# A change to a kernel

A Trainium2 kernel in raw Bass. Each change is traced through the code before it is run; then its result is given, and at the end why.

## The inputs

From the reference program:

~~~python
D_MODEL = 1024
BATCH = 1
SEQ = 512
DEPTH = 1
HEAD_DIM = D_MODEL // 16
RET_HEADS = 8
NSA_HEADS = 8
NSA_KV_GROUPS = 2
HEADS_PER_GROUP = NSA_HEADS // NSA_KV_GROUPS
RET_WIDTH = RET_HEADS * HEAD_DIM
NSA_WIDTH = NSA_HEADS * HEAD_DIM
MIX_WIDTH = RET_WIDTH + NSA_WIDTH
KV_WIDTH = NSA_KV_GROUPS * HEAD_DIM
RET_CHUNK = 128
RET_ROPE_BASE = 10000.0
NSA_ROPE_BASE = 500000.0
ROPE_DIM = HEAD_DIM // 4
CMP_BLOCK = 32
CMP_STRIDE = 16
CMP_HIDDEN = 256
SLC_BLOCK = 64
SLC_TOPK = 16
WINDOW = 512
NSA_QBLK = 64
NEG = -1e30
BIG = 1e9
EPS = 1e-6
SPLITS = (RET_WIDTH, RET_WIDTH, RET_WIDTH, RET_WIDTH, NSA_WIDTH, 6 * KV_WIDTH, 3 * NSA_HEADS, NSA_WIDTH)
PROJ_WIDTH = sum(SPLITS)
MLA_HEADS = 8
QK_NOPE = 64
QK_ROPE = 32
QK_HEAD = QK_NOPE + QK_ROPE
V_HEAD = 64
Q_LORA = 256
KV_LORA = 128
ROPE_THETA = 10000.0
Q_BLOCK = 128
RWKV_HEADS = 8
RWKV_HEAD = 64
RWKV_DIM = RWKV_HEADS * RWKV_HEAD
DECAY_LORA = 64
AAA_LORA = 64
GATE_LORA = 128
GN_EPS = 64e-5
PEER_HEADS = 8
TOPK = 16
def setup_inputs(seed=0):
    out = dict(first_inputs(seed))
    for name, value in second_inputs(seed + 1).items():
        if name != "x":
            out[name + "_2"] = value
    return out
def setup_inputs(seed=0):
    import zlib
    import numpy as np
    out = dict(_drawn_inputs(seed))
    spreads = {}
    factors = {'g_post': 3.475,
     'cmp_pe_k': 8.0,
     'cmp_w1_k': 3.345,
     'cmp_w2_k': 3.394,
     'cmp_pe_v': 8.0,
     'norm_mix_2': 5.172,
     'q_a_norm_2': 64.0,
     'w_uq_2': 19.383,
     'kv_a_norm_2': 64.0,
     'q_norm_2': 64.0,
     'k_norm_2': 64.0,
     'w_decay_up_2': 64.0,
     'w_aaa_up_2': 3.54,
     'aaa_base_2': 5.076,
     'k_k_2': 64.0,
     'k_a_2': 7.406,
     'r_k_2': 4.053,
     'ln_x_w_2': 64.0,
     'ln_x_b_2': 200.0,
     'norm_ffn_2': 37.6,
     'w_ukv_2': 4.844,
     'w_o_mla_2': 4.837,
     'decay_base_2': 8.0,
     'w_query_2': 8.0,
     'sub_keys1_2': 8.0,
     'sub_keys2_2': 8.0,
     'expert_down_2': 8.0,
     'expert_up_2': 8.0}
    for name, (base, spread) in spreads.items():
        noise = np.random.default_rng([zlib.crc32(name.encode()), seed]).standard_normal(out[name].shape)
        drawn = base * np.exp(spread * noise) if base else spread * noise
        out[name] = __import__('jax').numpy.asarray(drawn.astype(out[name].dtype))
    for name, factor in factors.items():
        out[name] = (out[name] * factor).astype(out[name].dtype)
    return out
~~~

## The kernel

This version passes the check below. Parts that the changes do not touch are left out, as marked.

~~~python
from contextlib import ExitStack
from dataclasses import dataclass
import numpy as np
import concourse.bass as bass
from concourse import mybir
F32 = mybir.dt.float32
F32R = mybir.dt.float32r
BF16 = mybir.dt.bfloat16
I32 = mybir.dt.int32
U32 = mybir.dt.uint32
ALU = mybir.AluOpType
ACT = mybir.ActivationFunctionType
AXX = mybir.AxisListType.X
ADD, SUB, MUL, MAX, MIN, EQ, POW = (ALU.add, ALU.subtract, ALU.mult, ALU.max, ALU.min, ALU.is_equal, ALU.pow)
P = 128
NT = 4
D = 1024
NJ = 8
H = 8
# ... lines 20 to 24 left out
NE_ = 24
# ... lines 26 to 76 left out
    def then_inc(self, sem, n):
        return self
# ... lines 79 to 84 left out
    def up(self, *key):
        self.n += self.step
        self.values[key] = self.n
        return self.sem, self.step
# ... lines 89 to 92 left out
    def now(self):
        return (self, self.n)
    def end(self):
        return (self, None)
# ... lines 97 to 100 left out
    def wait_ge(self, *values):
        for v in values:
            if v is None:
                continue
            s, n = v
            n = s.total if n is None else n
            if self.e is not None and self.seen.get(id(s), 0) < n:
                self.seen[id(s)] = n
                self.e.wait_ge(s.sem, n)
    def mark(self, name):
        self.marks[name] = [s.now() for s in self.sigs]
    def at(self, name):
        return self.marks.get(name, ()) if Eng.counting else self.marks[name]
# ... lines 114 to 124 left out
    def take(self, *key, at=None):
        if self.order is not None:
            prev = self.before.get(key)
        else:
            if at is None:
                at = self.turns[self.n] if self.turns else self.n % len(self.views)
                self.n += 1
            assert key not in self.used, key
            self.used.add(key)
            self.of[key] = at
            prev = self.held.get(at)
            self.held[at] = key
        if prev is None:
            return ()
        return self.back.get(prev, ()) if Eng.counting else self.back[prev]
    def __call__(self, *key):
        return self.views[self.of.get(key, 0) if Eng.counting else self.of[key]]
    def give(self, key, *values):
        self.back[key] = values
class Space:
    def __init__(self, ap, base, size):
        self.ap, self.at, self.end = ap, base, base + size
    def get(self, *shape):
        n = int(np.prod(shape))
        assert self.at + n <= self.end, (self.at, n, self.end)
        v = self.ap[:, self.at:self.at + n]
        self.at += n
        if len(shape) == 1:
            return v
        names = "abcd"[:len(shape)]
        return v.rearrange(f"p ({' '.join(names)}) -> p {' '.join(names)}",
                           **{names[k]: shape[k] for k in range(len(shape))})
# ... lines 157 to 160 left out
def tt(E, out_, a, b, op):
    return E.e.tensor_tensor(out_, a, b, op) if E.e else SKIP
def ts(E, out_, a, s1, s2, op0, op1=None):
    if not E.e:
        return SKIP
    return E.e.tensor_scalar(out_, a, s1, s2, op0, op1) if op1 is not None else E.e.tensor_scalar(out_, a, s1, None, op0)
def stt(E, out_, a, s, b, op0, op1):
    return E.e.scalar_tensor_tensor(out=out_, in0=a, scalar=s, in1=b, op0=op0, op1=op1) if E.e else SKIP
def red(E, out_, a, op, negate=None):
    return E.e.tensor_reduce(out_, a, AXX, op, negate=negate) if E.e else SKIP
def act(E, out_, a, f, **kw):
    return E.e.activation(out_, a, f, **kw) if E.e else SKIP
def cps(E, out_, a):
    return E.e.activation(out_, a, ACT.Copy) if E.e else SKIP
def cp(E, out_, a):
    return E.e.tensor_copy(out_, a) if E.e else SKIP
# ... lines 177 to 181 left out
    return E.e.matmul(out_, l, r, start=start, stop=stop) if E.e else SKIP
def dma(E, out_, in_):
    return E.e.dma_start(out_, in_) if E.e else SKIP
# ... lines 185 to 191 left out
    for _ in range(n):
        next(stream, None)
def drain(stream):
    for _ in stream:
        pass
def tr(E, out_, in_, ident):
    n = in_.shape[0]
    return E.e.transpose(out_, in_, ident[0:n, 0:n]) if E.e else SKIP
# ... lines 200 to 205 left out
def build(nc, A, out):
# ... lines 207 to 209 left out
    with ctx:
        T, V, S, G, Q = [Eng() for _ in range(5)]
# ... lines 212 to 216 left out
        def arrival(name):
            return Sig(ctx.enter_context(nc.semaphore(name)), 16)
# ... lines 219 to 228 left out
        nlow = 19816
        nph = alln - nlow
        hT_at, wslot_at, hi_at = 728, 7528, alln - 3 * 4096
        a_at, m_at = nlow + 8192, nlow + 16384
# ... lines 233 to 237 left out
        def rview(at, *shape):
            return Space(rpiece[at][:, :], 0, int(np.prod(shape))).get(*shape)
        root = Space(low[:, :], 0, nlow)
        cst = root.get(NCST)
        C = {}
# ... lines 243 to 246 left out
        ident = C["ident"]
# ... lines 248 to 250 left out
        hT = root.get(NJ, 512)
        gt1_2 = root.get(D)
        gt2_2 = root.get(D)
        colm = root.get(64)
# ... lines 255 to 261 left out
        whole = phase.rest()
        assert root.at == nlow
        hTl = rview(hT_at, NJ, 512)
        wlo = [rview(wslot_at + 4096 * i, 4096) for i in range(NW)]
        hTh = rview(hi_at, NJ, 512)
        whi = [rview(hi_at + 4096 * (i + 1), 4096) for i in range(2)]
        banks = [ctx.enter_context(nc.psum_tensor(f"ps{i}", [P, 512], F32))[:, :] for i in range(8)]
        ps, po = Slots(banks[0:6]), Slots(banks[6:8])
# ... lines 270 to 286 left out
        pem, dvem = steps(T, "pe_mod"), steps(V, "dve_mod")
        ct, cch = phase.get(32), phase.get(8)
        end = Space(high[:, :], nph - 1248, 1248)
        gcols = end.get(24 + 8 + 48 + 8 + 8)
        b1c, gp1, b2c, gp2, gp3 = (gcols[:, 0:24], gcols[:, 24:32], gcols[:, 32:80], gcols[:, 80:88], gcols[:, 88:96])
        posi = phase.get(16)
        pos = phase.get(16)
        G1 = phase.get(D)
# ... lines 295 to 304 left out
        MOD = [("col", "w_ada", w, 0, half, 8 * w) for w in range(2) for half in range(2)]
# ... lines 306 to 319 left out
        def q_mod(m):
            _, src, w, _, half, _ = MOD[m]
# ... lines 322 to 361 left out
        def v_mod_close(m):
            kind, _, _, _, half, to = MOD[m]
# ... lines 364 to 372 left out
        def v_finish_cols(base, bcol, bat, gp, dve, key):
            sh, sc = colm[:, base:base + 8], colm[:, base + 8:base + 16]
            V.wait_ge(dvem.now(), d_cols.end())
            tt(V, sh, sh, bcol[:, bat:bat + 8], ADD).then_inc(*dve.up("sh", key))
            tt(V, sc, sc, bcol[:, bat + 8:bat + 16], ADD).then_inc(*dve.up("sc", key))
            V.wait_ge(dve("sc", key))
            stt(V, sc, sc, 1.0, gp, ADD, MUL).then_inc(*dve.up("cols", key))
        def s_norm(t, x, xh, ss, sa, sg, *ready):
            S.wait_ge(*ready)
            act(S, xh[:, t, :], x[:, t, :], ACT.Square, accum_out=ss[:, t:t + 1]).then_inc(*sa.up("sq", t))
            if t % 2 == 0:
                S.wait_ge(sg("rms", t), sa("sq", t))
                act(S, xh[:, t, :], x[:, t, :], ACT.Copy, scale=ss[:, 4 + t:5 + t]).then_inc(*sa.up("xh", t))
        def v_norm(t, x, xh, ss, sa, sv, sg):
            r = ss[:, 4 + t:5 + t]
            V.wait_ge(sa("sq", t))
            ts(V, r, ss[:, t:t + 1], 1.0 / D, 1e-6, MUL, ADD).then_inc(*sv.up("ms", t))
            if t % 2:
                V.wait_ge(sg("rms", t))
                ts(V, xh[:, t, :], x[:, t, :], r, None, MUL).then_inc(*sv.up("xh", t))
        def g_norm(t, ss, sv, sg):
# ... lines 394 to 399 stand in the diff
                T.wait_ge(*ps.take("hT", st, j))
                b = ps("hT", st, j)
                for t in range(NT):
                    i = tr(T, b[:, t * P:(t + 1) * P], xh[:, t, j * P:(j + 1) * P], ident)
                i.then_inc(*sp.up("hT", j))
# ... lines 405 to 419 stand in the diff
                             (b2c, "b_ada_2_c"), (gp2, "norm_mix_2"), (gp3, "norm_ffn_2")):
                dma(Q, dst, A[src]).then_inc(*d_cols.up())
# ... lines 422 to 425 left out
        def act_start():
            S.wait_ge(d_cols.end())
            act(S, ct[:, 16:32], ct[:, 0:16], ACT.Tanh, scale=0.5).then_inc(*act0.up("tanh"))
# ... lines 429 to 435 left out
                cps(S, hT[:, j, :], ps("hT", 0, j)).then_inc(*act0.up("raw", j))
# ... lines 437 to 536 left out
        pe1, dve1, act1, pool1 = four("mix1")
        d_c1, d_cw = arrival("c1"), arrival("cmpw")
        ph = phase.rest()
# ... lines 540 to 548 left out
        mix = ph.get(NT, D)
# ... lines 550 to 567 left out
        st = ph.get(64)
# ... lines 569 to 578 left out
        def tok(t):
            return slice(t * P, (t + 1) * P)
# ... lines 581 to 621 left out
        def g_rope_part(sg, tm, key, x, n, half, cosa, sina, *ready, parts=P):
            u = tm(*key)[0:parts, 0:n * 4 * half].rearrange("p (a n h) -> p a n h", a=4, n=n)
            c_, s_ = bx(cosa, 1, (parts, n, half)), bx(sina, 1, (parts, n, half))
            x1, x2 = x[:, :, 0:half], x[:, :, half:2 * half]
# ... lines 626 to 674 left out
        def pe_ret(t):
            for e in range(2):
                T.wait_ge(act1("turn", "rq", t), act1("turn", "rk", t), *ps.take("rs", t, e))
                rows, b = slice(64 * e, 64 * e + 64), ps("rs", t, e)
# ... lines 679 to 766 left out
        def s_kv(t):
# ... lines 768 to 771 left out
            for kind in range(3):
                src = a[:, kind * 128:(kind + 1) * 128].rearrange("p (g d) -> p g d", g=2)
# ... lines 774 to 777 left out
            src = b[:, 0:128].rearrange("p (g d) -> p g d", g=2)
# ... lines 779 to 902 left out
        pe2, dve2, act2, pool2 = four("nsa")
        d_g1b, d_xt, d_xs1 = arrival("g1b"), arrival("xt"), arrival("xs1")
# ... lines 905 to 917 left out
        sm = a1.get(2, 64)
        att = a1.get(2, 512)
        au = a1.get(2, 512)
        G1b = kc2[0].rearrange("p a b -> p (a b)")[:, 0:D]
        xt = a1.get(NT, D)
# ... lines 923 to 949 left out
        def v_compress(late):
            V.wait_ge(d_cw.end())
            for x in range(2):
                for g in range(2):
                    for aa in range(2):
                        src = kc2[x][:, g, 1 + 16 * aa:1 + 16 * aa + 512].rearrange(
# ... lines 956 to 990 left out
        class Attn:
# ... lines 992 to 997 left out
                b = ps("S", self.sp, i)
# ... lines 999 to 1020 left out
                red(V, it.nmx, ps("S", self.sp, i)[:, 0:n], MAX, negate=True).then_inc(*self.sv.up("max", i))
# ... lines 1022 to 1024 left out
            def s_feed(self, i):
# ... lines 1026 to 1030 left out
                act(S, self.ring[i % 3][0][:, 0:n], ps("S", self.sp, i)[:, 0:n], ACT.Exp, bias=it.nmx, scale=it.scale,
                    accum_out=it.sum).then_inc(*self.sa.up("exp", i))
                ps.give(("S", self.sp, i), self.sa.now())
            def back(self, E, i):
                it = self.items[i]
                n = (it.t + 1) * P
                sig = self.sa if E is S else self.sv
# ... lines 1038 to 1087 left out
        for t in range(NT):
            for kind in range(2):
                for h in range(H):
                    rows, g, sv_ = slice(64 * (h % 2), 64 * (h % 2) + 64), h // 4, sm[:, t % 2, :]
                    at = 16 + 24 * kind
                    nsa_items.append(Head(
                        t, h, len(nsa_items), (t, kind), nqT[rows, h // 2, tok(t)], KT[rows, kind, g, 0:(t + 1) * P],
                        lambda kb, kind=kind, g=g: vs[:, kind, kb, g * 64:g * 64 + 64],
                        sv_[:, at + h:at + h + 1], sv_[:, at + 8 + h:at + 9 + h], 1.0, tuple))
        nsa = Attn(nsa_items, ring_a, pe2, dve2, act2)
        def pe_compressed(t, stage):
            if stage == 0:
                for e in range(2):
                    T.wait_ge(dve2("kcT"), *ps.take("cs", t, e))
                    rows, b = slice(64 * e, 64 * e + 64), ps("cs", t, e)
# ... lines 1103 to 1124 left out
                    tt(V, sc8.rearrange("p (a e) n -> p e a n", e=2)[:, e], halves(ps("cs", t, e), 4, 32),
                       bx(K1["cneg"][:, t * 32:t * 32 + 32], 1, (P, 4, 32)), ADD).then_inc(*dve2.up())
# ... lines 1127 to 1151 left out
        def v_weigh(it):
            if it.h < H - 1:
                return
            t, kind = it.bank
            sv_, at = sm[:, t % 2, :], 16 + 24 * kind
            gv = gl[:, t, :].rearrange("p (h c) -> p h c", c=3)
            u, b = au[:, (2 * t + kind) % 2, :], po(pe2, t, kind)
# ... lines 1159 to 1161 left out
            stt(V, sv_[:, at + 16:at + 24], sv_[:, at + 16:at + 24], 0.25, gv[:, :, 1 + kind], MUL, MUL).then_inc(*dve2.up())
            V.wait_ge(dve2.now(), pe2("O", it.i))
            if t:
# ... lines 1165 to 1174 stand in the diff
            tt(G, att[:, t % 2, :], att[:, t % 2, :], au[:, (2 * t + kind) % 2, :], ADD).then_inc(*pool2.up("att", t, kind))
            if kind == 1:
                G.wait_ge(pool2("att", t, 1), dve1("silu", "sg2", t))
# ... lines 1178 to 1185 stand in the diff
                if it.t == 0 and at < 4:
                    compressed(0, at)
                if it.t + 1 < NT and at in (5, 7, 9, 11):
# ... lines 1189 to 1200 left out
        def pool_nsa(late):
            g_rope_part(pool2, tmps, ("kc", 0), kcs[0:64], 2, 8, trig[0:64, 4, 0, 0:8], trig[0:64, 4, 1, 0:8],
                        act2("kcs"), parts=64)
            G.wait_ge(dve2("flat", 1))
            dma(G, G1b, A["g_post"].partition_broadcast(P)).then_inc(*d_g1b.up())
            dma(G, xt, A["x"].rearrange("(t p) d -> p t d", p=P)).then_inc(*d_xt.up())
            step(late, 16)
            nsa_run(G, nothing, g_weigh, late)
# ... lines 1209 to 1271 stand in the diff
                m = ss2[:, 0, t:t + 1]
                G.wait_ge(dve3("oms", t))
                tt(G, m, m, nhalf[:, 0:1], POW).then_inc(*pool3.up("orms", t))
                g_norm(t, sm[:, 1, :], dve3, pool3)
            meet(G, "out1")
        def sp_out1():
            for n in range(2):
                q_weights(("out1", n), (jn, rows8(A["w_out"][:, n * 512:n * 512 + 512])))
        pe4, dve4, act4, pool4 = four("mla")
        d_nrm, d_psz = arrival("nrm"), arrival("psz")
        d_ps = [arrival("ps0"), arrival("ps1")]
        ph = whole.rest()
# ... lines 1284 to 1296 left out
        sq = m2.get(2, H, 96)
# ... lines 1298 to 1312 left out
                    x = mm(T, ps("ps", i)[:, 0:n], hT[:, j, tok(t)], w[:, j, :], j == 0, j == NJ - 1)
# ... lines 1314 to 1322 left out
                cps(S, pst[:, i % 2, 0:n], ps("ps", i)[:, 0:n]).then_inc(*act4.up("ps", i))
# ... lines 1324 to 1344 left out
        def attend(E, done=nothing):
# ... lines 1346 to 1441 left out
        def v_qk_norm(t):
            q_, k_ = qk[:, t % 2, 0], qk[:, t % 2, 1]
            ms = mst[:, t, 8:32]
# ... lines 1445 to 1483 left out
        def pool_mla():
# ... lines 1485 to 1495 left out
            for t in range(NT):
                q_, k_ = qk[:, t % 2, 0], qk[:, t % 2, 1]
                ms = mst[:, t, 8:32]
# ... lines 1499 to 1641 left out
            mm(T, ps("up", t, 0), loT[0:64, 0], wup[0:64, 0:512], True, True).then_inc(*pe5.up())
            mm(T, ps("up", t, 1), loT[64:128, 0], wup[64:128, 0:512], True, True).then_inc(*pe5.up())
            mm(T, ps("up", t, 2), loT[:, 1], wup[:, 512:1024], True, True).then_inc(*pe5.up("up", t))
        def v_up(t):
            V.wait_ge(pe5("up", t), d_row.end())
            tt(V, L, ps("up", t, 0), dbase, ADD).then_inc(*dve5.up())
            ps.give(("up", t, 0), dve5.now())
            tt(V, a_, ps("up", t, 1), abase, ADD).then_inc(*dve5.up("up", t))
# ... lines 1650 to 1654 left out
            cps(S, gs[t % 2], ps("up", t, 2)).then_inc(*act5.up("g", t))
# ... lines 1656 to 1808 left out
                    i = mm(T, ps("sa", t, c)[rw, tok(p)], WT[:, c, p], Tc[:, p], True, True)
# ... lines 1810 to 1817 left out
                    b = ps("st", t, c)
# ... lines 1819 to 1836 left out
                tt(V, SA[rw, :], ps("sa", t, c)[rw, :], U[rw, :], ADD).then_inc(*dve5.up("sa", t, c))
# ... lines 1838 to 1841 left out
                    tt(V, Tn, Tc, v4(ps("st", t, c)), ADD).then_inc(*dve5.up("Tn", t, c))
# ... lines 1843 to 1972 left out
        def dve_rwkv():
# ... lines 1974 to 2041 left out
                step(between, 4)
                state = dve_state(t)
# ... lines 2044 to 2055 stand in the diff
            side = first_tile(S)
            for i, _ in enumerate(attend(S)):
                step(side, FIRST_AT.count(i))
# ... lines 2059 to 2064 left out
            for t in range(NT):
# ... lines 2066 to 2098 left out
                cps(S, U, ps("u", t)).then_inc(*act5.up("u", t))
                ps.give(("u", t), act5.now())
                S.wait_ge(pe5("wt", t))
                for c in range(2):
                    cps(S, WT[:, c], v64(ps("wt", t, c))).then_inc(*act5.up("wt", t))
# ... lines 2104 to 2109 left out
                step(between, 2)
                state = act_state(t)
            step(state, 3)
# ... lines 2113 to 2119 stand in the diff
            s_block(0)
            drain(gates)
        def pool_rwkv():
# ... lines 2123 to 2187 left out
        actw, dvew, poolw = steps(S, "act_split"), steps(V, "dve_split"), steps(G, "pool_split")
        HI = Slots(whi)
        STREAM = [rows8(A[nm]) for nm in ("w_o_mla_2", "w_o_rwkv_2")]
        STREAM += [rows8(A["w_out_2"][:, n * 512:n * 512 + 512]) for n in range(2)]
        STREAM += [rows8(A["w_query_2"][:, n * 512:n * 512 + 512]) for n in range(4)]
        FIRST_DOWN = len(STREAM)
# ... lines 2194 to 2197 left out
        DOWN_AT, UP_AT = {}, {}
# ... lines 2199 to 2205 left out
        def low_of(i):
            return (G, poolw) if 5 <= i < FIRST_MAIN else (V, dvew)
        def q_block(i):
            src = STREAM[i]
# ... lines 2210 to 2216 left out
        def s_block(k):
            S.wait_ge(loaded("s", k), *HI.take("s", k))
            for x, c in enumerate(CHUNKS):
                cps(S, HI("s", k)[:, c], W("s", k)[:, c]).then_inc(*actw.up(k, x))
        def low_block(E, k):
            for x, c in enumerate(CHUNKS):
                E.wait_ge(actw(k, x))
                tt(E, wlo[W.of.get(("s", k), 0)][:, c], W("s", k)[:, c], HI("s", k)[:, c].bitcast(F32), SUB).then_inc(
                    *low_of(k)[1].up(k, x))
        def s_enter(i):
            if i + 1 < len(STREAM):
                s_block(i + 1)
# ... lines 2229 to 2237 stand in the diff
        def mm3(out_, lh, ll, rh, rl, start, stop):
            mm(T, out_, lh, rh, start, False)
            mm(T, out_, lh, rl, False, False)
            return mm(T, out_, ll, rh, False, stop)
        def up_chunk(b, wh, wl, m):
            c = slice(m * P, (m + 1) * P)
            for j in range(NJ):
                i = mm3(b, wh[:, j, c], wl[:, j, c], hTh[:, j, :], hTl[:, j, :], j == 0, j == NJ - 1)
            return i
        pe6, dve6, act6, pool6 = four("out2")
        d_gate = [arrival("gate0"), arrival("gate1")]
        d_or, d_x2, d_xs2 = arrival("or"), arrival("x2"), arrival("xs2")
        ph = Space(high[:, :], NT * 512, hi_at - nlow - NT * 512)
        xt6 = ph.get(NT, D)
# ... lines 2252 to 2260 stand in the diff
            return slice(n * 512, n * 512 + 512)
        def pe_split_into(w):
            src = omla if w == 0 else orr
            for j in range(4):
                T.wait_ge(*ps.take("oT", w, j), d_or.end() if w else None)
                for t in range(NT):
# ... lines 2267 to 2320 stand in the diff
                for n in range(2):
                    if n and not w:
                        low_enter(V, w)
                    for t in range(NT):
                        b, gate = ps("o2", w, n, t), gates_[w][:, t, half(n)]
# ... lines 2326 to 2344 stand in the diff
        def act_out2():
# ... lines 2346 to 2361 stand in the diff
        def pool_out2():
            G.wait_ge(d_y.end())
            dma(G, orr, oro.rearrange("(t p) d -> p t d", p=P)).then_inc(*d_or.up())
            for n in range(2):
                for t in range(NT):
                    G.wait_ge(dve6("o2", 1, n, t))
                    m = mix6[:, t, half(n)]
                    tt(G, m, m, gates_[1][:, t, half(n)], ADD).then_inc(*pool6.up("mix", n, t))
            G.wait_ge(dve6("o2", 0, 1, NT - 1))
# ... lines 2371 to 2381 stand in the diff
        def sp_out2(gates):
            sp_end(NT - 1)
            for E in ALL:
# ... lines 2385 to 2387 left out
            drain(gates)
            q_block(1)
            Q.wait_ge(d_gt[0].end(), d_gt[1].end())
# ... lines 2391 to 2406 stand in the diff
        sk = early.get(2, P)
        qT = early.get(16, 512)
        sb_ = early.get(2, 16, P)
# ... lines 2410 to 2418 left out
        UST = Slots(ustb, [(u, m) for u in range(NE_) for m in range(4)])
        def pe_early():
            for u in range(NE_):
                wh, wl = pe_enter(FIRST_DOWN + u, NJ)
                for m in range(4):
# ... lines 2424 to 2428 left out
                    if m < 3:
                        wh, wl = pe_enter(FIRST_DOWN + u, NJ)
        def act_early():
            for u in range(NE_):
                s_enter(FIRST_DOWN + u)
                for m in range(4):
                    S.wait_ge(pee(u, m), *UST.take(u, m))
                    act(S, UST(u, m), ps("early", u, m), ACT.Gelu_apprx_tanh).then_inc(*acte.up(u, m))
# ... lines 2437 to 2442 left out
                    yield
        def sp_early():
            for u in range(NE_):
# ... lines 2446 to 2453 stand in the diff
                T.wait_ge(act7("q", 3, 3), d_sk.end(), *ps.take("sc", t, n))
                for m in range(4):
                    i = mm(T, ps("sc", t, n)[:, m * P:(m + 1) * P], qT[:, 4 * n + m, tok(t)], sk[:, m % 2, :], True, True)
                i.then_inc(*pe7.up("sc", t, n))
        def s_scores(t):
            if t >= 2:
                S.wait_ge(dve7("i2", t - 2, "sub", 15))
            for n in range(4):
                S.wait_ge(pe7("sc", t, n))
                cps(S, sb_[:, t % 2, 4 * n:4 * n + 4, :], v4(ps("sc", t, n))).then_inc(*act7.up("sc", t, n))
                ps.give(("sc", t, n), act7.now())
        def v_top16(t, what, n, src, vals, idx, side):
# ... lines 2466 to 2468 left out
            for m in range(n):
                V.wait_ge(dve7("v1", t, what, m))
                top8_at(V, idx(m)[:, 0:8], vals(m)[:, 0:8], src(m)).then_inc(*dve7.up("i1", t, what, m))
            step(side)
            for m in range(n):
                V.wait_ge(dve7("i1", t, what, m))
                top8_off(V, src(m), vals(m)[:, 0:8], src(m), NEGF).then_inc(*dve7.up("off", t, what, m))
            step(side)
            for m in range(n):
                V.wait_ge(dve7("off", t, what, m))
                top8(V, vals(m)[:, 8:16], src(m)).then_inc(*dve7.up("v2", t, what, m))
            step(side)
            for m in range(n):
                V.wait_ge(dve7("v2", t, what, m))
                top8_at(V, idx(m)[:, 8:16], vals(m)[:, 8:16], src(m)).then_inc(*dve7.up("i2", t, what, m))
# ... lines 2484 to 2495 stand in the diff
        def pe_ids(t):
            T.wait_ge(dve7("gate", t), *ps.take("ids", t))
            for w in range(3):
                i = tr(T, ps("ids", t)[:, tok(w)], ids[:, w, :], ident)
            i.then_inc(*pe7.up("ids", t))
        def s_ids(t):
            S.wait_ge(pe7("ids", t))
            cps(S, hkT[:, :, tok(t)], ps("ids", t)[:, 0:384].rearrange("p (a b) -> p a b", a=3)).then_inc(*act7.up("ids", t))
# ... lines 2504 to 2516 left out
                cps(S, hTh[:, j, :], hT[:, j, :]).then_inc(*actw.up("hTh", j, 1))
# ... lines 2518 to 2541 left out
        def dve_top(side):
# ... lines 2543 to 2547 left out
            def rows(x):
# ... lines 2549 to 2687 left out
        UNITS = [(u,) for u in ORDER]
        GB = Slots([ls.get(NTB, 4, TB) for _ in range(2)], UNITS)
        assert ls.at == a_at - nlow
        AB = Slots([ls.get(4, 512) for _ in range(4)], UNITS)
        Al = [rview(a_at + 2048 * i, 4, 512) for i in range(4)]
        assert ls.at == m_at - nlow
        AH = Slots([rview(m_at + 2048 * i, 4, 512) for i in range(2)], UNITS)
        xo = Space(high[:, :], a_at - nlow, 4096).get(NT, D)
        def g_fetch(u):
            k = GB.of[u,]
            G.wait_ge(*GB.take(u))
            dma(G, GB(u).rearrange("p b a t -> p b (a t)"), gd_[:, :, 4 * u:4 * u + 4, :].rearrange("b p a t -> p b (a t)")).then_inc(
# ... lines 2700 to 2706 stand in the diff
            for m in range(4):
                a = AB(u)[:, m, :]
                V.wait_ge(d_a[AB.of[u,]](u) if u < NE_ else act9("gelu", u, m))
                a4 = a.rearrange("p (b t) -> p b t", b=NTB)
                tt(V, a4, a4, GB(u)[:, :, m, :], MUL).then_inc(*dve9.up("gated", u, m))
                V.wait_ge(act9("hi", u, m))
                tt(V, Al[AB.of[u,]][:, m, :], a, AH(u)[:, m, :].bitcast(F32), SUB).then_inc(*dve9.up("lo", u, m))
            GB.give((u,), dve9.now())
        def s_gates(u):
            S.wait_ge(*AH.take(u))
            for m in range(4):
                S.wait_ge(dve9("gated", u, m))
                cps(S, AH(u)[:, m, :], AB(u)[:, m, :]).then_inc(*act9.up("hi", u, m))
        def pe_compute(u):
            wh, wl = pe_enter(DOWN_AT[u], NJ)
# ... lines 2722 to 2731 left out
        def pe_sum(u):
            wh, wl = pe_enter(UP_AT[u], 4)
            T.wait_ge(dve9("lo", u, 3))
            for t in range(NT):
                for n in range(2):
                    T.wait_ge(*ps.take("y", u, t, n))
                    for m in range(4):
                        i = mm3(ps("y", u, t, n), AH(u)[:, m, tok(t)], Al[AB.of[u,]][:, m, tok(t)], wh[:, m, half(n)],
                                wl[:, m, half(n)], m == 0, m == 3)
                    i.then_inc(*pe9.up("y", u, t, n))
            pe_leave(UP_AT[u], pe9)
            AB.give((u,), pe9.now())
# ... lines 2744 to 2750 stand in the diff
                    V.wait_ge(pe9("y", u, t, n))
                    if before is None:
                        cp(V, y, ps("y", u, t, n)).then_inc(*dve9.up("y", u, t, n))
# ... lines 2754 to 2760 left out
        def late(u):
            return u is not None and u >= NE_
# ... lines 2763 to 2876 left out
        for _ in range(2):
# ... lines 2878 to 2937 left out
    A = {}
    for name, (shape, dt) in shapes.items():
        A[name] = nc.dram_tensor("in_" + name, shape, dt, kind="ExternalInput").ap()
    for name, shape in (("xs", (512, D)), ("ps", (513, RW)), ("orw", (512, 512)), ("gd", (16, P, P, 32)), ("gt", (2, P, NT, D)), ("au", (NE_, P, 2048))):
        A[name] = nc.dram_tensor("scratch_" + name, shape, F32, kind="Internal").ap()
# ... lines 2943 to 2952 left out
~~~

## The check

Each version is built for the chip and then run in the instruction-level simulator with its race detector on. The run must end, and the outputs must be finite and agree with the reference within bounds. A version can fail by a data race, a semaphore race, a deadlock, NaN or inf, wrong values, a read of memory that it has not written, or a refusal by the build. The simulator fills memory that was never written with NaN and refuses most reads of bytes that still belong to an earlier tile. The race detector takes semaphore waits and drains, with what follows from them, as order. Queue order serves between TensorE's matmuls and transposes, except in the row-tile case below; on another engine it does not order a compute instruction's write after an earlier compute instruction's read, whatever the distance. It also counts as data races, when nothing orders them, two engines on one PSUM bank and 32-partition quadrant, reads included; two matmuls from different row tiles of one tiling mode into one bank and quadrant; and two Pool instructions in which different Q7 cores both read or both write the same 16 partitions, the cores being counted from each operand's start partition. A wait on an engine's compute instruction covers its earlier compute instructions. Most reads of SBUF or PSUM bytes last written under another tensor's name are refused, padding included.

## Change 1, to the kernel above

~~~diff
--- before.py
+++ after.py
@@ -394,6 +394,36 @@
             r = ss[:, 4 + t:5 + t]
             G.wait_ge(sv("ms", t))
             tt(G, r, r, nhalf[:, 0:1], POW).then_inc(*sg.up("rms", t))
+        def s_norm_last(x, xh, ss, sa, sg, *ready):
+            t = NT - 1
+            for n in range(2):
+                h = slice(n * 512, n * 512 + 512)
+                S.wait_ge(ready[n])
+                act(S, xh[:, t, h], x[:, t, h], ACT.Square, accum_out=ss[:, 8 + n:9 + n]).then_inc(*sa.up("sq", t, n))
+            S.wait_ge(sg("rms", t), sa("sq", t, 1))
+            act(S, xh[:, t, 0:512], x[:, t, 0:512], ACT.Copy, scale=ss[:, 4 + t:5 + t]).then_inc(*sa.up("xh", t))
+        def v_norm_last(x, xh, ss, sa, sv, sg):
+            t = NT - 1
+            r = ss[:, 4 + t:5 + t]
+            V.wait_ge(sa("sq", t, 0))
+            ts(V, ss[:, 8:9], ss[:, 8:9], D * 1e-6, None, ADD).then_inc(*sv.up("ms0", t))
+            V.wait_ge(sa("sq", t, 1), sv("ms0", t))
+            ts(V, r, ss[:, 9:10], ss[:, 8:9], 1.0 / D, ADD, MUL).then_inc(*sv.up("ms", t))
+            V.wait_ge(sg("rms", t))
+            ts(V, xh[:, t, 512:1024], x[:, t, 512:1024], r, None, MUL).then_inc(*sv.up("xh", t))
+        def row_bank(st, j):
+            return po if st and j in (0, NJ - 1) else ps
+        def pe_rows(name, st, src, sp, ready):
+            for t in range(NT):
+                for j in range(NJ):
+                    T.wait_ge(*ready(t, j // 4))
+                    if t == 0:
+                        T.wait_ge(*row_bank(st, j).take(name, st, j))
+                    i = tr(T, row_bank(st, j)(name, st, j)[:, tok(t)], src[:, t, j * P:(j + 1) * P], ident)
+                    if t == NT - 1:
+                        i.then_inc(*sp.up(name, j))
+        def normed(sa, sv):
+            return lambda t, n: [(sv if (n if t == NT - 1 else t % 2) else sa)("xh", t)]
         def pe_hT(xh, st, sp, sa, sv):
             T.wait_ge(*[(sv if t % 2 else sa)("xh", t) for t in range(NT)], d_cst.end())
             for j in range(NJ):
@@ -405,15 +435,15 @@
         def s_hT(st, base, sp, sa, cols):
             for j in range(1, NJ, 2):
                 S.wait_ge(sp("hT", j), cols)
-                act(S, hT[:, j, :], ps("hT", st, j), ACT.Identity, scale=colm[:, base + 8 + j:base + 9 + j],
+                act(S, hT[:, j, :], row_bank(st, j)("hT", st, j), ACT.Identity, scale=colm[:, base + 8 + j:base + 9 + j],
                     bias=colm[:, base + j:base + j + 1]).then_inc(*sa.up("hT", j))
-                ps.give(("hT", st, j), sa.now())
+                row_bank(st, j).give(("hT", st, j), sa.now())
         def v_hT(st, base, sp, sv, cols):
             for j in range(0, NJ, 2):
                 V.wait_ge(sp("hT", j), cols)
-                ts(V, hT[:, j, :], ps("hT", st, j), colm[:, base + 8 + j:base + 9 + j], colm[:, base + j:base + j + 1],
+                ts(V, hT[:, j, :], row_bank(st, j)("hT", st, j), colm[:, base + 8 + j:base + 9 + j], colm[:, base + j:base + j + 1],
                    MUL, ADD).then_inc(*sv.up("hT", j))
-                ps.give(("hT", st, j), sv.now())
+                row_bank(st, j).give(("hT", st, j), sv.now())
         def sp_start():
             dma(Q, cst, A["cst"]).then_inc(*d_cst.up())
             for dst, src in ((ct[:, 0:8], "c"), (ct[:, 8:16], "c_2"), (b1c, "b_ada_c"), (gp1, "g_pre"),
@@ -1165,10 +1195,17 @@
                 V.wait_ge(pool2("att", t - 1, kind))
             tt(V, h3(u), halves(b, H, 64), bx(sv_[:, at + 16:at + 24], 2, (P, H, 64)), MUL).then_inc(*dve2.up("weighed", t, kind))
             po.give((pe2, t, kind), dve2.now())
+            if (t, kind) == (NT - 1, 1):
+                V.wait_ge(dve2("weighed", t, 1), pool2("att", t, 0))
+                tt(V, att[:, t % 2, :], att[:, t % 2, :], u, ADD).then_inc(*dve2.up("att", t, 1))
+                V.wait_ge(dve2("att", t, 1))
+                tt(V, mix[:, t, 512:1024], mix[:, t, 512:1024], att[:, t % 2, :], MUL).then_inc(*dve2.up("mixed", t))
         def g_weigh(it):
             if it.h < H - 1:
                 return
             t, kind = it.bank
+            if (t, kind) == (NT - 1, 1):
+                return
             G.wait_ge(dve2("weighed", t, kind), dve2("co", t))
             if kind:
                 G.wait_ge(pool2("att", t, 0))
@@ -1178,8 +1215,14 @@
                 tt(G, mix[:, t, 512:1024], mix[:, t, 512:1024], att[:, t % 2, :], MUL).then_inc(*pool2.up("mixed", t))
         def nothing(*_):
             pass
+        def v_ready_out1():
+            V.wait_ge(dvem.now(), d_g1b.end())
+            tt(V, G1, G1, G1b, MUL).then_inc(*dve2.up("G1"))
+            v_finish_cols(16, b2c, 0, gp2, dve2, 1)
         def nsa_run(E, compressed, done, late):
             for i, it in enumerate(nsa_items):
+                if E is V and i == 48:
+                    v_ready_out1()
                 for _ in nsa.feed(E, i, done):
                     step(late)
                 at = i % 16
@@ -1209,63 +1252,65 @@
         pe3, dve3, act3, pool3 = four("out1")
         y2 = mix
         ss2 = sm
-        def pe_into_hT(src, st, sp, *ready):
-            T.wait_ge(*ready)
-            for j in range(NJ):
-                T.wait_ge(*ps.take("into", st, j))
-                for t in range(NT):
-                    i = tr(T, ps("into", st, j)[:, tok(t)], src[:, t, j * P:(j + 1) * P], ident)
-                i.then_inc(*sp.up("into", j))
-        def into_hT(E, st, sp, sig, *ready):
+        def into_hT(E, st, sp, sig):
             for j in range(1 if E is V else 0, NJ, 2):
-                E.wait_ge(sp("into", j), *ready)
-                (cps if E is S else cp)(E, hT[:, j, :], ps("into", st, j)).then_inc(*sig.up("into", j))
-                ps.give(("into", st, j), sig.now())
+                E.wait_ge(sp("into", j))
+                (cps if E is S else cp)(E, hT[:, j, :], row_bank(st, j)("into", st, j)).then_inc(*sig.up("into", j))
+                row_bank(st, j).give(("into", st, j), sig.now())
+        def mixed(t, n):
+            return [(dve2 if t == NT - 1 else pool2)("mixed", t) if n else pool1("gated", t)]
         def pe_out1():
-            pe_into_hT(mix, 1, pe3, *[pool2("mixed", t) for t in range(NT)], *[pool1("gated", t) for t in range(NT)])
-            T.wait_ge(act3("into", 6), dve3("into", 7))
+            pe_rows("into", 1, mix, pe3, mixed)
             for t in range(NT):
                 for n in range(2):
                     T.wait_ge(loaded("out1", n), *ps.take("out1", t, n))
                     w = jn(W("out1", n))
                     for j in range(NJ):
+                        T.wait_ge((dve3 if j % 2 else act3)("into", j))
                         i = mm(T, ps("out1", t, n), hT[:, j, tok(t)], w[:, j, :], j == 0, j == NJ - 1)
                     i.then_inc(*pe3.up("out1", t, n))
             for n in range(2):
                 W.give(("out1", n), pe3.now())
-            pe_hT(mix, 1, pe3, act3, dve3)
+            pe_rows("hT", 1, mix, pe3, normed(act3, dve3))
             meet(T, "out1")
         def dve_out1():
-            V.wait_ge(dvem.now(), d_g1b.end())
-            tt(V, G1, G1, G1b, MUL).then_inc(*dve3.up("G1"))
-            v_finish_cols(16, b2c, 0, gp2, dve3, 1)
             into_hT(V, 1, pe3, dve3)
             for t in range(NT):
                 for n in range(2):
                     cs = slice(n * 512, n * 512 + 512)
-                    V.wait_ge(act3("osq", t, n), dve3("G1"))
+                    V.wait_ge(act3("osq", t, n), dve2("G1"))
+                    if n:
+                        m = ss2[:, 0, t:t + 1]
+                        V.wait_ge(dve3("oms0", t))
+                        ts(V, m, ss2[:, 0, 9 + 2 * t:10 + 2 * t], s0, 1.0 / D, ADD, MUL).then_inc(*dve3.up("oms", t))
                     tt(V, y2[:, t, cs], ps("out1", t, n), G1[:, cs], MUL).then_inc(*dve3.up("y2", t, n))
                     ps.give(("out1", t, n), dve3.now())
-                m = ss2[:, 0, t:t + 1]
-                tt(V, m, ss2[:, 0, 8 + 2 * t:9 + 2 * t], ss2[:, 0, 9 + 2 * t:10 + 2 * t], ADD).then_inc(*dve3.up())
-                V.wait_ge(dve3.now())
-                ts(V, m, m, 1.0 / D, 1e-6, MUL, ADD).then_inc(*dve3.up("oms", t))
+                    if n == 0:
+                        s0 = ss2[:, 0, 8 + 2 * t:9 + 2 * t]
+                        ts(V, s0, s0, D * 1e-6, None, ADD).then_inc(*dve3.up("oms0", t))
                 V.wait_ge(pool3("orms", t), dve3("y2", t, 1), d_xt.end())
-                stt(V, xt[:, t, :], y2[:, t, :], m, xt[:, t, :], MUL, ADD).then_inc(*dve3.up("x1", t))
-                v_norm(t, xt, mix, sm[:, 1, :], act3, dve3, pool3)
-            v_hT(1, 16, pe3, dve3, dve3("cols", 1))
+                if t < NT - 1:
+                    stt(V, xt[:, t, :], y2[:, t, :], m, xt[:, t, :], MUL, ADD).then_inc(*dve3.up("x1", t))
+                    v_norm(t, xt, mix, sm[:, 1, :], act3, dve3, pool3)
+            for n in range(2):
+                cs = slice(n * 512, n * 512 + 512)
+                stt(V, xt[:, t, cs], y2[:, t, cs], m, xt[:, t, cs], MUL, ADD).then_inc(*dve3.up("x1", t, n))
+            v_norm_last(xt, mix, sm[:, 1, :], act3, dve3, pool3)
+            v_hT(1, 16, pe3, dve3, dve2("cols", 1))
             meet(V, "out1")
         def act_out1():
             into_hT(S, 1, pe3, act3)
-            S.wait_ge(pool2("mixed", NT - 1))
+            S.wait_ge(dve2("mixed", NT - 1))
             for t in range(NT):
                 for n in range(2):
                     S.wait_ge(pe3("out1", t, n), act3.now())
                     act(S, au[:, 0, :], ps("out1", t, n), ACT.Square,
                         accum_out=ss2[:, 0, 8 + 2 * t + n:9 + 2 * t + n]).then_inc(*act3.up("osq", t, n))
-                s_norm(t, xt, mix, sm[:, 1, :], act3, pool3, dve3("x1", t))
+                if t < NT - 1:
+                    s_norm(t, xt, mix, sm[:, 1, :], act3, pool3, dve3("x1", t))
+            s_norm_last(xt, mix, sm[:, 1, :], act3, pool3, dve3("x1", t, 0), dve3("x1", t, 1))
             dma(S, A["xs"].rearrange("(t p) d -> p t d", p=P), xt).then_inc(*d_xs1.up())
-            s_hT(1, 16, pe3, act3, dve3("cols", 1))
+            s_hT(1, 16, pe3, act3, dve2("cols", 1))
             meet(S, "out1")
         def pool_out1():
             for t in range(NT):
@@ -2044,12 +2089,11 @@
             drain(state)
             V.mark("matrices")
             V.wait_ge(dve5.now())
-            v_split_copy(0)
+            v_split_low(0)
             v_mean(NT - 1)
             v_var(NT - 1)
             v_end(NT - 1)
             meet(V, "rwkv")
-            v_split_low(0)
             low_block(V, 0)
         def act_rwkv():
             gates = act_gates()
@@ -2113,7 +2157,6 @@
             step(gates, 8)
             drain(state)
             S.mark("rwkv")
-            S.wait_ge(*V.at("matrices"))
             s_split_into(0)
             step(gates, 8)
             meet_marked(S, "rwkv")
@@ -2229,9 +2272,12 @@
         def low_enter(E, i):
             if i + 1 < len(STREAM) and low_of(i + 1)[0] is E:
                 low_block(E, i + 1)
-        def pe_enter(i, rows):
-            T.wait_ge(low_of(i)[1](i, 3))
+        def pe_enter(i, rows, whole=True):
+            if whole:
+                T.wait_ge(low_of(i)[1](i, 3))
             return [x.rearrange("p (j n) -> p j n", j=rows) for x in (HI("s", i), wlo[W.of.get(("s", i), 0)])]
+        def pe_chunk(i, x):
+            T.wait_ge(low_of(i)[1](i, x))
         def pe_leave(i, sig):
             W.give(("s", i), sig.now())
             HI.give(("s", i), sig.now())
@@ -2252,9 +2298,9 @@
         mix6 = ph.get(NT, D)
         orr = ph.get(NT, 512)
         assert ph.at == a_at - nlow + 4096
-        oT = [ph.get(4, 512) for _ in range(2)]
+        ph.get(2, 4, 512)
         oTl = [rview(a_at + 4096 + 2048 * i, 4, 512) for i in range(2)]
-        oTh = [rview(nlow, 4, 512), rview(a_at + 2048, 4, 512)]
+        oTh = [rview(nlow, 4, 512), oTl[0]]
         ss6 = ph.get(16)
         gates_ = [xt6, Space(high[:, :], hi_at - nlow, 4096).get(NT, D)]
         def half(n):
@@ -2267,54 +2313,55 @@
                     i = tr(T, ps("oT", w, j)[:, tok(t)], src[:, t, j * P:(j + 1) * P], ident)
                 i.then_inc(*pe6.up("oT", w, j))
         def s_split_into(w):
-            for j in (0, 2):
-                S.wait_ge(pe6("oT", w, j))
-                cps(S, oT[w][:, j, :], ps("oT", w, j)).then_inc(*act6.up("oT", w, j))
-                ps.give(("oT", w, j), act6.now())
-            S.wait_ge(pe6("oT", w, 3))
             for j in range(4):
-                S.wait_ge((dve6 if j % 2 else act6)("oT", w, j))
-                cps(S, oTh[w][:, j, :], oT[w][:, j, :]).then_inc(*act6.up("oTh", w, j))
-        def v_split_copy(w):
-            for j in (1, 3):
-                V.wait_ge(pe6("oT", w, j))
-                cp(V, oT[w][:, j, :], ps("oT", w, j)).then_inc(*dve6.up("oT", w, j))
-                ps.give(("oT", w, j), dve6.now())
+                S.wait_ge(pe6("oT", w, j if w else 3))
+                cps(S, oTh[w][:, j, :], ps("oT", w, j)).then_inc(*act6.up("oTh", w, j))
         def v_split_low(w):
             for j in range(4):
                 V.wait_ge(act6("oTh", w, j))
-                tt(V, oTl[w][:, j, :], oT[w][:, j, :], oTh[w][:, j, :].bitcast(F32), SUB).then_inc(*dve6.up("oTl", w, j))
+                tt(V, oTl[w][:, j, :], ps("oT", w, j), oTh[w][:, j, :].bitcast(F32), SUB).then_inc(*dve6.up("oTl", w, j))
+                ps.give(("oT", w, j), dve6.now())
+        def s_split_rows():
+            for j in range(NJ):
+                S.wait_ge(pe6("into", j))
+                cps(S, hTh[:, j, :], row_bank(2, j)("into", 2, j)).then_inc(*actw.up("hTh", j, 0))
+        def v_split_rows():
+            for j in range(NJ):
+                V.wait_ge(actw("hTh", j, 0))
+                tt(V, hTl[:, j, :], row_bank(2, j)("into", 2, j), hTh[:, j, :].bitcast(F32), SUB).then_inc(*dvew.up("hTl", j, 0))
+                row_bank(2, j).give(("into", 2, j), dvew.now())
         def pe_out2():
             for w in range(2):
                 if w:
                     pe_split_into(w)
-                wh, wl = pe_enter(w, 4)
-                T.wait_ge(dve6("oTl", w, 3))
+                wh, wl = pe_enter(w, 4, whole=False)
                 for n in range(2):
                     for t in range(NT):
                         T.wait_ge(*ps.take("o2", w, n, t))
                         for j in range(4):
+                            T.wait_ge(dve6("oTl", w, j))
+                            pe_chunk(w, j)
                             i = mm3(ps("o2", w, n, t), oTh[w][:, j, tok(t)], oTl[w][:, j, tok(t)], wh[:, j, half(n)],
                                     wl[:, j, half(n)], j == 0, j == 3)
                         i.then_inc(*pe6.up("o2", w, n, t))
                 pe_leave(w, pe6)
-            pe_into_hT(mix6, 2, pe6, *[pool6("mix", n, t) for n in range(2) for t in range(NT)])
+            pe_rows("into", 2, mix6, pe6, lambda t, n: [pool6("mix", n, t)])
             for n in range(2):
-                wh, wl = pe_enter(2 + n, NJ)
+                wh, wl = pe_enter(2 + n, NJ, whole=False)
                 for t in range(NT):
                     T.wait_ge(*ps.take("x3", n, t))
                     for j in range(NJ):
                         T.wait_ge(dvew("hTl", j, 0))
+                        pe_chunk(2 + n, j // 2)
                         i = mm3(ps("x3", n, t), hTh[:, j, tok(t)], hTl[:, j, tok(t)], wh[:, j, :], wl[:, j, :], j == 0, j == NJ - 1)
                     i.then_inc(*pe6.up("x3", n, t))
                 pe_leave(2 + n, pe6)
-            pe_hT(mix6, 3, pe6, act6, dve6)
+            pe_rows("hT", 3, mix6, pe6, normed(act6, dve6))
             meet(T, "out2")
             T.wait_ge(d_xs2.end())
         def dve_out2():
             for w in range(2):
                 if w:
-                    v_split_copy(w)
                     v_split_low(w)
                     low_enter(V, w)
                 V.wait_ge(d_gate[w].end())
@@ -2326,19 +2373,19 @@
                         V.wait_ge(pe6("o2", w, n, t))
                         stt(V, gate if w else mix6[:, t, half(n)], gate, 1.0, b, ADD, MUL).then_inc(*dve6.up("o2", w, n, t))
                         ps.give(("o2", w, n, t), dve6.now())
-            into_hT(V, 2, pe6, dve6)
-            for j in range(NJ):
-                V.wait_ge(actw("hTh", j, 0))
-                tt(V, hTl[:, j, :], hT[:, j, :], hTh[:, j, :].bitcast(F32), SUB).then_inc(*dvew.up("hTl", j, 0))
+            v_split_rows()
             for n in range(2):
                 low_enter(V, 2 + n)
                 for t in range(NT):
+                    if n == 1 and t:
+                        v_norm(t - 1, xt6, mix6, ss6, act6, dve6, pool6)
                     V.wait_ge(pe6("x3", n, t), pe6("into", NJ - 1))
                     stt(V, mix6[:, t, half(n)], ps("x3", n, t), 0.5, gt1_2[:, half(n)], MUL, MUL).then_inc(*dve6.up("x3", n, t))
                     ps.give(("x3", n, t), dve6.now())
-                    if n == 1 and t:
-                        v_norm(t - 1, xt6, mix6, ss6, act6, dve6, pool6)
-            v_norm(NT - 1, xt6, mix6, ss6, act6, dve6, pool6)
+            x = xt6[:, NT - 1, half(1)]
+            V.wait_ge(dve6("x3", 1, NT - 1), d_x2.end())
+            tt(V, x, x, mix6[:, NT - 1, half(1)], ADD).then_inc(*dve6.up("sum"))
+            v_norm_last(xt6, mix6, ss6, act6, dve6, pool6)
             v_hT(3, 32, pe6, dve6, dve4("cols", 2))
             meet(V, "out2")
             V.wait_ge(d_xs2.end())
@@ -2346,16 +2393,13 @@
             s_enter(0)
             s_split_into(1)
             s_enter(1)
-            into_hT(S, 2, pe6, act6)
-            for j in range(NJ):
-                S.wait_ge((dve6 if j % 2 else act6)("into", j))
-                cps(S, hTh[:, j, :], hT[:, j, :]).then_inc(*actw.up("hTh", j, 0))
+            s_split_rows()
             for n in range(2):
                 s_enter(2 + n)
                 for t in range(NT):
                     if n == 1 and t:
                         s_norm(t - 1, xt6, mix6, ss6, act6, pool6, pool6("x3", 1, t - 1))
-            s_norm(NT - 1, xt6, mix6, ss6, act6, pool6, pool6("x3", 1, NT - 1))
+            s_norm_last(xt6, mix6, ss6, act6, pool6, pool6("x3", 0, NT - 1), dve6("sum"))
             s_hT(3, 32, pe6, act6, dve4("cols", 2))
             meet(S, "out2")
             S.wait_ge(d_xs2.end())
@@ -2371,11 +2415,12 @@
             dma(G, xt6, A["xs"].rearrange("(t p) d -> p t d", p=P)).then_inc(*d_x2.up())
             for n in range(2):
                 for t in range(NT):
-                    G.wait_ge(dve6("x3", n, t), d_x2.end())
-                    x = xt6[:, t, half(n)]
-                    tt(G, x, x, mix6[:, t, half(n)], ADD).then_inc(*pool6.up("x3", n, t))
                     if n == 1 and t:
                         g_norm(t - 1, ss6, dve6, pool6)
+                    if (n, t) != (1, NT - 1):
+                        G.wait_ge(dve6("x3", n, t), d_x2.end())
+                        x = xt6[:, t, half(n)]
+                        tt(G, x, x, mix6[:, t, half(n)], ADD).then_inc(*pool6.up("x3", n, t))
             g_norm(NT - 1, ss6, dve6, pool6)
             meet(G, "out2")
             G.wait_ge(d_xs2.end())
@@ -2391,16 +2436,16 @@
             dma(Q, gates_[1], A["gt"][1]).then_inc(*d_gate[1].up())
             for i in range(4):
                 q_enter(i)
-            Q.wait_ge(*[pool6("x3", n, t) for n in range(2) for t in range(NT)])
+            Q.wait_ge(pool6("x3", 1, NT - 2), dve6("sum"))
             dma(Q, A["xs"].rearrange("(t p) d -> p t d", p=P), xt6).then_inc(*d_xs2.up())
             Q.wait_ge(d_xs2.end())
         pe7, dve7, act7, pool7 = four("top")
         pee, acte = steps(T, "pe_early"), steps(S, "act_early")
         d_sk = arrival("sk")
-        d_au = [arrival("u0"), arrival("u1")]
+        d_au = [arrival(f"u{i}") for i in range(4)]
         ph = Space(high[:, :], 0, hi_at - nlow)
         hkT = ph.get(3, 512)
-        ustb = [ph.get(512) for _ in range(2)]
+        ustb = [ph.get(512) for _ in range(4)]
         ids = ph.get(3, P)
         early0 = ph.at
         early = ph.rest()
@@ -2446,8 +2491,8 @@
                 q_enter(FIRST_DOWN + u)
                 for m in range(4):
                     Q.wait_ge(acte(u, m))
-                    dma(Q, A["au"][u][:, half(m)], UST(u, m)).then_inc(*d_au[m % 2].up(u, m))
-                    UST.give((u, m), d_au[m % 2](u, m))
+                    dma(Q, A["au"][u][:, half(m)], UST(u, m)).then_inc(*d_au[m].up(u, m))
+                    UST.give((u, m), d_au[m](u, m))
                     yield
         def pe_scores(t):
             for n in range(4):
@@ -2484,12 +2529,13 @@
             step(side)
         def pe_query():
             for n in range(4):
-                wh, wl = pe_enter(4 + n, NJ)
+                wh, wl = pe_enter(4 + n, NJ, whole=False)
                 for m in range(4):
                     T.wait_ge(*ps.take("query", n, m))
                     c = slice(m * P, (m + 1) * P)
                     for j in range(NJ):
                         T.wait_ge(dvew("hTl", j, 1))
+                        pe_chunk(4 + n, j // 2)
                         i = mm3(ps("query", n, m), wh[:, j, c], wl[:, j, c], hTh[:, j, :], hTl[:, j, :], j == 0, j == NJ - 1)
                     i.then_inc(*pe7.up("q", n, m))
                 pe_leave(4 + n, pe7)
@@ -2700,7 +2746,7 @@
                 *d_g[k].up(u))
             if u < NE_:
                 k = AB.of[u,]
-                G.wait_ge(d_au[0](u, 2), d_au[1](u, 3), *AB.take(u))
+                G.wait_ge(*[d_au[m](u, m) for m in range(4)], *AB.take(u))
                 dma(G, AB(u).rearrange("p m t -> p (m t)"), A["au"][u]).then_inc(*d_a[k].up(u))
         def v_gates(u):
             V.wait_ge(d_g[GB.of[u,]](u))
@@ -2744,7 +2790,7 @@
             AH.give((u,), pe9.now())
         def v_sum(u, before):
             if before is None:
-                V.wait_ge(d_au[0].end(), d_au[1].end())
+                V.wait_ge(*[d.end() for d in d_au])
             for t in range(NT):
                 for n in range(2):
                     y = Y[:, t, half(n)]
~~~

### Trace

1. Hunks in order.
   - New `s_norm_last`, `v_norm_last`, `row_bank`, `pe_rows`, `normed`. They touch `ss` columns 8 and 9, `mix`, and `po` banks 6-7 for j = 0 and 7.
   - `s_hT`/`v_hT` use `row_bank`.
   - NSA: the last gating (3,1) moves from Pool to Vector.
   - `v_ready_out1` runs at item 48.
   - out1: transposes run row by row, and the statistics are folded.
   - rwkv end: `v_split_low(0)` moves before the meet, and S loses its wait on `V.at("matrices")`.
   - `pe_enter(whole=False)` with `pe_chunk`.
   - out2: `oT` SBUF staging goes, `oTh[1]` becomes `oTl[0]`, rows are split from PSUM, and the final sum moves to V.
   - `ustb` grows to 4 slots, `d_au` to 4 semaphores.
   - Query waits by chunk.

2. Does Vector's last NSA gating lose an input? `au[:, 1, :]` is written after `pool2("att", 2, 1)`. V then waits `dve2("weighed",3,1), pool2("att",3,0)`, adds into `att[:,1,:]`, waits `dve2("att",3,1)` and multiplies `mix[:,3,512:1024]`. Pool formerly waited `dve1("silu","sg2",3)`; that is a Vector instruction, and the wait on a later Vector instruction covers it. Pool returns for (3,1). The consumers `mixed(3,1)` and `act_out1` now name `dve2("mixed",3)`. Closed.

3. `pe_rows`, "into", st 1. At t = 0, j = 0 and 7 take one `po` slot each, and j = 1..6 take six consecutive `ps` slots, all distinct, so eight banks are open. For (t,n) = (0,0) the wait is `pool1("gated",0)`; for (3,1) it is `dve2("mixed",3)`. Increments come at t = 3 only, after all four columns of that bank. S or V then reads bank j while PE writes bank j+1. The previous holders are given back by V or S before the new results are needed, so no cycle forms. out1 matmul j waits `act3` for even j and `dve3` for odd j, which matches `into_hT`'s start indices.

4. out1 statistics. At n = 0, V waits `osq(t,0)`, then s0 += D·1e-6. At n = 1 it waits `osq(t,1)` and `oms0`, then m = (s1 + s0)/D. This equals the old mean plus 1e-6. `s0` is an fp32 [P,1] pointer scalar, which the Trainium skill's Vector page allows. For t = 3, `t` and `m` survive the loop, and `x1(3,n)` is written per half. S squares half n into `mix` after `x1(3,n)`, which is the reader of `y2` there. `v_norm_last` waits `sq(3,1)` and `ms0`; Pool's power waits `ms`. S scales half 0 after `rms`, V half 1 after `rms`. `normed` picks act for (3,0) and dve for (3,1). Closed.

5. `v_ready_out1` at item 48. G1b's DMA is issued by Pool after `dve2("flat",1)` and before its items, so `d_g1b.end()` is reachable. Are G1 and `colm[16:32]` complete? `dvem.now()` covers only modulation instructions already emitted. The `late` stream steps inside every feed, 48 items by then, but its length and contents are left out. This stays a residual risk, with no printed line against it.

6. rwkv end, removed wait on "matrices". S writes `oTh[0] = rview(nlow,4,512)`, columns 0-2047 of high. The out2 space starts at NT*512 = 2048, which fits a 2048-column tensor kept below it, `omla` [NT,512]; the `j if w else 3` wait fits the same reading, since all four transposes read `omla` before any overwrite. `omla`'s allocation is left out, so this is only consistent with the print. The old staging `oT[0]` stood at 2048+4096+4096+2048 = 12288, the same bytes as `oTl[0]` at a_at+4096−nlow = 12288. The removed wait protected S's writes there. V alone writes them now, after `V.wait_ge(dve5.now())` and after `act6("oTh",0,j)`, which brings S's and PE's earlier work.

7. Does holding the four "oT" banks longer block PE? V gives each after its subtraction. V waits only for S's copy, and S for `pe6("oT",0,3)`. V does this before its meet and S before its own, so there is no cycle in the printed lines. Two `ps` banks stay free meanwhile. The subtraction reads one PSUM input and one SBUF input on Vector: legal. S reads bank j before V does, ordered by `oTh`.

8. `oTh[1]` over `oTl[0]`: 12288-14335. S writes it after `pe6("oT",1,j)`, issued on PE after every w = 0 matmul; matmuls complete in program order, as the Trainium skill's PSUM page states. `oTl[1]` stands at 14336 and `orr` at 10240, both disjoint. Each j can go alone.

9. `s_split_rows` writes `hTh`, the bytes of `gates_[1]`. Chunk j covers `gates_[1][:, j//2, half(j%2)]`. Pool's `mix(1,t)` reads half 1 of row t. "into" 0 increments at t = 3, after PE waited `mix(1,2)` at t = 2, j = 4; chunks 0-3 cover rows 0 and 1, both read by then. Chunks 4-7 cover rows 2 and 3, and "into" 4 waits `mix(1,3)`. A fault was plausible here, but the loop order closes it. Vector's writes to those rows precede the Pool reads. `hTl` goes over `hT`, as the in-place form did, and its PE readers are earlier.

10. Chunk waits. For i = 0, 1 the four rows are 1024 wide, so chunk j is row j. For i = 2..7 eight rows of 512 give j//2 in 0..3. The definition of `CHUNKS` is left out; four chunks are implied by `(i, 3)`, equal quarters are the natural fit. The low chunk waits for the high chunk, so both halves are covered.

11. x3 and the last norm. V at n = 1, t = 1: `v_norm(0)` waits `sq(0)`, which needs `pool6("x3",1,0)`, which needs `dve6("x3",1,0)`, already issued. Pool runs `g_norm(0)` before its x3(1,1), and `ms(0)` is issued. Last trip: V runs `v_norm(2)`, x3(1,3), then the sum after `d_x2.end()`. Pool skips (1,3). S waits `pool6("x3",0,3)` and "sum". Q waits `pool6("x3",1,2)`, which covers x3(0,3), and "sum". `ss6` has 16 columns, and 8 and 9 are inside.

12. `UST`: four slots by turns, so slot m holds (u,m). `d_au[m]` is raised again only after S waited `d_au[m](u,m)`. One semaphore thus serves one in-flight slot, as the Trainium skill's DMA page asks. `g_fetch` waits all four. The added 1024 columns give `early0` = 1536+2048+384 = 3968. The visible part is 3968+256+8192+4096 = 16512 columns against at least 20480, with the rest left out, so the total cannot be formed.

13. No printed line yields a fault. The riskiest new access is S's write of `hTh` over `gates_[1]`, closed by `pool6("mix", n, t)` in `pe_rows`' order. Remaining doubt lies in the contents of `late` before item 48 and in unseen space sums. The forecast is a pass.

Verdict before the run: it passes the check (chance of passing: 80 in 100).

### Result

The version passed the check. It also gave the right result on a Trainium2 chip.

## Why change 1 passed

A near version failed with a data race:

~~~text
PsumBankConflict: PSUM bank conflict (core 0): Activation READ(ps0) and the earlier DVE READ(ps0) both use PSUM bank 0, partitions 0-31, and nothing orders them: the earlier instruction is DVE instruction #420 and engine Activation is only synchronized with DVE instructions through #419.
Prior Instruction I-4874 : DVE TensorTensor wait:S[pe_out1]>=9 out=[dt.float32@high_set+3196:[[33392, 128], [1, 512]]] in=[dt.float32@ps0_set:[[512, 128], [1, 512]], dt.float32@high_set+72:[[33392, 128], [1, 512]]] op=AluOpType.mult  update:S[dve_out1]++1
[cut]
~~~

From that version to this one:

~~~diff
--- before.py
+++ after.py
@@ -1279,14 +1279,14 @@
                 for n in range(2):
                     cs = slice(n * 512, n * 512 + 512)
-                    V.wait_ge(pe3("out1", t, n), dve2("G1"))
+                    V.wait_ge(act3("osq", t, n), dve2("G1"))
+                    if n:
+                        m = ss2[:, 0, t:t + 1]
+                        V.wait_ge(dve3("oms0", t))
+                        ts(V, m, ss2[:, 0, 9 + 2 * t:10 + 2 * t], s0, 1.0 / D, ADD, MUL).then_inc(*dve3.up("oms", t))
                     tt(V, y2[:, t, cs], ps("out1", t, n), G1[:, cs], MUL).then_inc(*dve3.up("y2", t, n))
-                    ps.give(("out1", t, n), dve3.now(), act3("osq", t, n))
+                    ps.give(("out1", t, n), dve3.now())
                     if n == 0:
                         s0 = ss2[:, 0, 8 + 2 * t:9 + 2 * t]
-                        V.wait_ge(act3("osq", t, 0))
                         ts(V, s0, s0, D * 1e-6, None, ADD).then_inc(*dve3.up("oms0", t))
-                m = ss2[:, 0, t:t + 1]
-                V.wait_ge(act3("osq", t, 1), dve3("oms0", t))
-                ts(V, m, ss2[:, 0, 9 + 2 * t:10 + 2 * t], s0, 1.0 / D, ADD, MUL).then_inc(*dve3.up("oms", t))
                 V.wait_ge(pool3("orms", t), dve3("y2", t, 1), d_xt.end())
                 if t < NT - 1:
~~~

The easiest place to break is the double read of each `ps("out1", t, n)` bank: Activation squares it into `au`, and Vector multiplies it by `G1`. Both follow `pe3("out1", t, n)`, and both are reads. The check counts two engines on one PSUM bank and quadrant as a race, reads included; the Trainium skill's PSUM page says colliding reads raise `PSUM_COLLISION` and mostly return wrong data.

`V.wait_ge(act3("osq", t, n), dve2("G1"))` keeps it right: Vector's read starts after Activation's square has completed. That wait also makes `ps.give(("out1", t, n), dve3.now())` enough, because Vector's product comes after Activation's read.

The near version had `V.wait_ge(pe3("out1", t, n), dve2("G1"))`. Its message names I-4874, a Vector multiply waiting only for `S[pe_out1]>=9`, reading `ps0`, against an Activation READ of `ps0` synchronized with Vector only through #419. Giving back both readers' signals there protected the next matmul's write, not the readers from each other. The message does not identify the Activation instruction; it is likely the `osq` square of the same bank. The passing order also lets the `oms` sum run before the second product, since both partial sums are ready.

The trace in hindsight. The forecast was right. No step decided the real risk: step 4 quotes the wait on `osq(t,n)` only for the statistics and never says that it separates two readers of one PSUM bank, and step 13 names `hTh` over `gates_[1]` as riskiest instead.

Step 6, "V alone writes them now": by the new `oTh` list S writes those bytes too, for w = 1 through `oTh[1]` = `oTl[0]`, as step 8 itself says.

The other numbers recount correctly, among them 12288, 14336, 3968 and 16512. Steps 5 (`late`), 6 (`omla`), 10 (`CHUNKS`) and 12 (space) rested on left-out lines. The result settles step 5's doubt about `G1` and `colm` and step 12's space for this build.

To carry over. When a change moves waits around a PSUM bank that both ScalarE and VectorE read, check that one reader waits for the other's completion; a shared wait on the matmul, and a release that lists both readers, do not order the two reads.
